# A change to a kernel

A Trainium2 kernel in raw Bass. Each change is traced through the code before it is run; then its result is given, and at the end why.

## The inputs

From the reference program:

~~~python
D_MODEL = 1024
BATCH = 1
SEQ = 256
DEPTH = 2
D_MIX = D_MODEL
MLSTM_HEADS = 4
MLSTM_DQK = D_MODEL // 8
MLSTM_DV = D_MODEL // 8
MLSTM_WIDTH = MLSTM_HEADS * MLSTM_DV
CONV_WIDTH = D_MIX - MLSTM_WIDTH
CONV_K = 3
CHUNK = 64
N_GROUPS = 4
EXPERTS_PER_GROUP = 4
TOP_K = 2
D_EXPERT = D_MODEL // 2
ALPHA = (2 * DEPTH) ** 0.25
BETA = (8 * DEPTH) ** -0.25
LN_EPS = 1e-5
IN_SIZES = (MLSTM_HEADS * MLSTM_DQK, MLSTM_HEADS * MLSTM_DQK, MLSTM_WIDTH, MLSTM_WIDTH,
            MLSTM_HEADS, MLSTM_HEADS, CONV_WIDTH, CONV_WIDTH, CONV_WIDTH)
D_IN = sum(IN_SIZES)
kernel_name = 'hybrid_mlstm_shortconv_hiermoe_deepnorm_adaln'
_drawn_inputs = setup_inputs
def setup_inputs(seed: int = 0) -> dict:
    key = jax.random.key(seed)
    ks = jax.random.split(key, 24)
    nrm = jax.random.normal
    H = MLSTM_HEADS
    G, E, F = N_GROUPS, EXPERTS_PER_GROUP, D_EXPERT
    x = nrm(ks[0], (BATCH, SEQ, D_MODEL), jnp.float32)
    c = nrm(ks[1], (BATCH, D_MODEL), jnp.float32)
    w_ada = nrm(ks[2], (DEPTH, D_MODEL, 6 * D_MODEL)) * (0.2 * D_MODEL ** -0.5)
    b_ada = 0.02 * nrm(ks[3], (DEPTH, 6 * D_MODEL))
    w_in = nrm(ks[4], (DEPTH, D_MODEL, D_IN)) * D_MODEL ** -0.5
    b_i = 0.1 * nrm(ks[5], (DEPTH, H))
    b_f = jnp.linspace(3.0, 6.0, H)[None, :] + 0.1 * nrm(ks[6], (DEPTH, H))
    b_gates = jnp.concatenate([b_i, b_f], axis=-1)
    mh_norm_w = 1.0 + 0.02 * nrm(ks[7], (DEPTH, MLSTM_WIDTH))
    w_conv = nrm(ks[8], (DEPTH, CONV_K, CONV_WIDTH)) * CONV_K ** -0.5
    w_out = nrm(ks[9], (DEPTH, D_MIX, D_MODEL)) * (BETA * D_MIX ** -0.5)
    ln1_g = 1.0 + 0.02 * nrm(ks[10], (DEPTH, D_MODEL))
    ln1_b = 0.02 * nrm(ks[11], (DEPTH, D_MODEL))
    w_grp = nrm(ks[12], (DEPTH, D_MODEL, G)) * D_MODEL ** -0.5
    b_grp = 0.01 * nrm(ks[13], (DEPTH, G))
    w_router = nrm(ks[14], (DEPTH, D_MODEL, G * E)) * D_MODEL ** -0.5
    b_router = 0.01 * nrm(ks[15], (DEPTH, G * E))
    w_gate = nrm(ks[16], (DEPTH, G, E, D_MODEL, F)) * D_MODEL ** -0.5
    w_up = nrm(ks[17], (DEPTH, G, E, D_MODEL, F)) * D_MODEL ** -0.5
    w_down = nrm(ks[18], (DEPTH, G, E, F, D_MODEL)) * (BETA * F ** -0.5)
    ln2_g = 1.0 + 0.02 * nrm(ks[19], (DEPTH, D_MODEL))
    ln2_b = 0.02 * nrm(ks[20], (DEPTH, D_MODEL))
    return {'x': x, 'c': c, 'w_ada': w_ada, 'b_ada': b_ada, 'w_in': w_in, 'b_gates': b_gates,
            'mh_norm_w': mh_norm_w, 'w_conv': w_conv, 'w_out': w_out, 'ln1_g': ln1_g,
            'ln1_b': ln1_b, 'w_grp': w_grp, 'b_grp': b_grp, 'w_router': w_router,
            'b_router': b_router, 'w_gate': w_gate, 'w_up': w_up, 'w_down': w_down,
            'ln2_g': ln2_g, 'ln2_b': ln2_b}
def setup_inputs(seed=0):
    import zlib
    import numpy as np
    out = dict(_drawn_inputs(seed))
    spreads = {}
    factors = {'mh_norm_w': 8.0, 'b_grp': 23.018, 'b_router': 20.486}
    for name, (base, spread) in spreads.items():
        noise = np.random.default_rng([zlib.crc32(name.encode()), seed]).standard_normal(out[name].shape)
        drawn = base * np.exp(spread * noise) if base else spread * noise
        out[name] = jnp.asarray(drawn.astype(out[name].dtype))
    for name, factor in factors.items():
        out[name] = (out[name] * factor).astype(out[name].dtype)
    return out
~~~

## The kernel

This version passes the check below. Parts that the changes do not touch are left out, as marked.

~~~python
from contextlib import ExitStack
import concourse.bass as bass
from concourse import mybir
ACT = mybir.ActivationFunctionType
ALU = mybir.AluOpType
AX = mybir.AxisListType
F32 = mybir.dt.float32
BF16 = mybir.dt.bfloat16
I32 = mybir.dt.int32
P = 128
HEADS = 4
EPS = 1e-5
CAP = 64
MASKED = -1e30
def trunk_kernel(nc, x, c, w_ada, b_ada, w_in, b_gates, mh_norm_w, w_conv, w_out, ln1_g, ln1_b,
                 w_grp, b_grp, w_router, b_router, w_gate, w_up, w_down, ln2_g, ln2_b, out):
    _, SEQ, D = x.shape
    DEPTH = w_in.shape[0]
    G, E, _, F = w_gate.shape[1:]
    T = SEQ // P
    KC = D // P
# ... lines 22 to 25 left out
    EXPERTS = G * E
    PAIRS = EXPERTS // 2
    ROUNDS = SEQ // CAP
    NMOD = 6 * D // P
    ALPHA = float((2 * DEPTH) ** 0.25)
# ... lines 31 to 33 left out
    COLS = 512
    ADA_UNIT = [0, 1, 2, 3, 6, 7, 9, 10, 12, 13, 19, 20]
    PROJ_UNIT = [4, 5, 8, 11, 14, 15, 16]
    WOUT_UNIT = [17, 18]
# ... lines 38 to 46 left out
    with ctx:
        def sb(name, shape, dt=F32):
            return ctx.enter_context(nc.sbuf_tensor(name, shape, dt))
        def sem(name):
            return ctx.enter_context(nc.semaphore(name))
        bank = [ctx.enter_context(nc.psum_tensor(f"bank{i}", [P, COLS], F32)) for i in range(8)]
        ring = [sb(f"ring{i}", [P, KC, COLS]) for i in range(RING)]
        w_gates_sb = sb("w_gates_sb", [P, DEPTH, KC, 8])
# ... lines 55 to 61 stand in the diff
        pick_i = sb("pick_i", [8, HEADS])
        pick_f = sb("pick_f", [8, HEADS])
# ... lines 64 to 70 stand in the diff
        b_ada_col = sb("b_ada_col", [P, DEPTH, NMOD])
        w_conv_col = sb("w_conv_col", [P, DEPTH, 3 * CH])
# ... lines 73 to 76 left out
        gate_row = sb("gate_row", [P, D])
        acc = sb("acc", [P, GATE2 - 4, COLS])
        gate2 = acc[:, 0:2, :].rearrange("p a n -> p (a n)")
        mod = sb("mod", [P, 4, KC])
        part = sb("part", [P, 2, COLS])
        X = sb("X", [P, T, D])
        uT = sb("uT", [P, KC, SEQ])
# ... lines 84 to 90 left out
        mixT = sb("mixT", [P, KC, SEQ])
# ... lines 92 to 103 left out
        den = sb("den", [P, T, HEADS])
# ... lines 105 to 111 stand in the diff
        rstd = sb("rstd", [P, 8])
        nt = sb("nt", [P, 8])
# ... lines 114 to 137 stand in the diff
        flag = sb("flag", [1, DEPTH], I32)
        disp = [ccT[:, i, :].rearrange("p (t s) -> p t s", t=T) for i in range(2)]
        dispw = [ccT[:, 2 + i, :].rearrange("p (t s) -> p t s", t=T) for i in range(2)]
# ... lines 141 to 151 left out
        route_landed = sem("route_landed")
# ... lines 153 to 159 left out
        mod_ready, gate_row_ready = sem("mod_ready"), sem("gate_row_ready")
        xT_ready, uT_act, uT_dve = sem("xT_ready"), sem("uT_act"), sem("uT_dve")
# ... lines 162 to 165 left out
        proj_done, proj_act, proj_dve = sem("proj_done"), sem("proj_act"), sem("proj_dve")
# ... lines 167 to 173 stand in the diff
        dve_step, act_step = sem("dve_step"), sem("act_step")
# ... lines 175 to 194 left out
        main = ExpertSems("")
# ... lines 196 to 210 left out
        def arrived(eng, l, u, more=0):
# ... lines 212 to 218 left out
        def released(eng, l, u):
            if u in ADA_UNIT:
                i = ADA_UNIT.index(u)
                if i in WEIGHED:
                    eng.wait_ge(weighed, 8 * l + i - 3)
                else:
                    eng.wait_ge(ada_sum, ada_turn(l, i) + 1)
# ... lines 226 to 232 stand in the diff
        def expert_released(eng, n, j):
            if j < 4:
                eng.wait_ge((main.gate, main.up)[j // 2], 2 * n + j % 2 + 1)
            else:
                eng.wait_ge(main.down, 3 * n + 2 * (j % 2) + 1)
        def expert_dma(eng, l, p, j, s, signal):
            rows = 4 if j < 4 else 2
            first = (l * EXPERTS + 2 * p) * (rows // 2)
            both = slice(first, first + rows) if isinstance(first, int) else bass.ds(first, rows)
# ... lines 242 to 247 stand in the diff
        def load_gates(eng, l):
            eng.dma_start(b_gates_col[:, l:l + 1], b_gates[l].rearrange("(k a) -> k a", a=1)).then_inc(small_landed[l], 16)
            eng.dma_start(w_gates_sb[:, l, :, :], w_in[l].rearrange("(k p) n -> p k n", p=P)[:, :, COL_GATES:COL_GATES + 8]).then_inc(small_landed[l], 16)
# ... lines 251 to 286 left out
        def _(pool):
            def select(t, pattern, base, cm, op, fill):
                return pool.affine_select(out=t, in_=t, compare_op=op, fill=fill, base=base,
                                          pattern=pattern, channel_multiplier=cm)
# ... lines 291 to 298 left out
            def load_route(i):
                pool.dma_start(b_route_row[:, i, 0:G], b_grp[i].partition_broadcast(P)).then_inc(route_landed, 16)
                pool.dma_start(b_route_row[:, i, G:G + EXPERTS], b_router[i].partition_broadcast(P)).then_inc(route_landed, 16)
                for c in range(0, KC, 2):
                    o = rows_of(c).start
                    for w, n0, n1 in ((w_grp, 0, G), (w_router, G, G + EXPERTS)):
                        pool.dma_start(w_route_sb[:, i, c:c + 2, n0:n1],
                                       w[i, o:o + SEQ, :].rearrange("(p j) n -> p j n", j=2)).then_inc(route_landed, 16)
            pool.memset(ident[:, :], 0.0).then_inc(const_step, 1)
# ... lines 308 to 313 stand in the diff
            pool.memset(pick_negf[:, :], 0.0).then_inc(const_step, 1)
            pool.memset(head_row[:, :, :], 0.0).then_inc(const_step, 1)
            pool.wait_ge(const_step, 9)
            select(ident[:, :], [[-1, P]], 0, 1, ALU.not_equal, 1.0).then_inc(const_step, 1)
# ... lines 318 to 321 left out
            select(causal[:, 0:SEQ], [[1, SEQ]], 0, -1, ALU.is_ge, MASKED).then_inc(const_step, 1)
            select(causal[:, SEQ:SEQ + P], [[1, P]], 0, -1, ALU.is_ge, MASKED).then_inc(const_step, 1)
            select(before[:, :], [[1, P]], 0, -1, ALU.is_gt, 0.0).then_inc(const_step, 1)
            select(pick_i[:, :], [[-1, HEADS]], 0, 1, ALU.not_equal, 1.0).then_inc(const_step, 1)
# ... lines 326 to 334 stand in the diff
            pool.memset(fold[:, :], 0.0).then_inc(const_step, 1)
            for r in range(4):
                pool.wait_ge(const_step, 24 + r)
                select(fold[:, :], [[-1, G + EXPERTS]], -32 * r, 1, ALU.not_equal, 1.0).then_inc(const_step, 1)
# ... lines 339 to 351 left out
        def _(pe):
# ... lines 353 to 362 left out
            def ada_extract(l, i):
                if i in WEIGHED:
                    pe.wait_ge(weighed, 8 * l + i - 3)
                    rows, sums = ones, weighed_sums(i)
                else:
                    pe.wait_ge(ada_part, ada_turn(l, i) + 1)
                    rows, sums = partials, part[:, i % 2, :]
                if i // 2 * 2 in (GATE1, GATE2):
                    last = pe.matmul(bank[4 + i % 2][:, :], rows[:, :], sums, start=True, stop=True)
                else:
                    for q in range(4):
                        cols, to = slice(q * P, (q + 1) * P), 4 * i + q
                        if i >= 4:
                            cols = slice(q // 2 * SEQ + q % 2, (q // 2 + 1) * SEQ, 2)
                            to = 4 * (i - i % 2) + 4 * (q // 2) + 2 * (i % 2) + q % 2
                        last = pe.matmul(bank[6][:, to:to + 1], sums[:, cols],
                                         rows[:, 0:1], start=True, stop=True)
                last.then_inc(ada_ext, 1)
# ... lines 381 to 386 left out
            def transpose_x(ready, value, step, cols):
                for t in range(T):
                    pe.wait_ge(ready, value + t * step)
                    for kc in range(KC):
                        o = (kc % 2) * SEQ + t * P
                        last = pe.transpose(bank[kc // 2][:, o:o + P], X[:, t, cols(kc)], ident[:, :])
                        if kc % 2 and t == T - 1:
                            last.then_inc(xT_ready, 1)
            def wait_block(l, b):
                if b >= 4:
                    if b - 4 < 16:
# ... lines 398 to 409 stand in the diff
                w = ring[slot(l, PROJ_UNIT[u])]
# ... lines 411 to 428 left out
            def gather(S, n, b):
# ... lines 430 to 433 left out
                for kc in range(KC):
                    for t in range(T):
# ... lines 436 to 442 stand in the diff
                    here(h)
# ... lines 444 to 523 left out
            for l in range(DEPTH):
                ada_units(l, 0, 4)
                if l == 0:
# ... lines 527 to 535 stand in the diff
                pe.wait_ge(const_step, 28)
                pe.wait_ge(gates_copied, l + 1)
                pe.matmul(bank[3][0:8, SEQ:2 * SEQ], fold[:, 0:8], quarters[:, :], start=True, stop=True).then_inc(gates_ready, 1)
# ... lines 539 to 572 left out
                proj_channels(l, 6, 20)
# ... lines 574 to 579 stand in the diff
                    for t in range(T):
                        o = (h % 2) * SEQ + t * P
# ... lines 582 to 618 stand in the diff
                pe.transpose(bank[5][0:1, 0:P], pmax[:, :], ident[:, :]).then_inc(pmaxT_done, 1)
                for p in range(PAIRS):
# ... lines 621 to 641 left out
                pe.matmul(bank[0][:, :], zeros[:, 0:P], zeros[:, :], start=False, stop=True,
                          skip_group_check=True).then_inc(y_done, 1)
        @block.scalar
        def _(act):
            steps = [0]
            def link(ins):
                steps[0] += 1
                ins.then_inc(act_step, 1)
                act.wait_ge(act_step, steps[0])
            def ada_copies(l, first, n):
                for i in range(first, first + n):
                    act.wait_ge(ada_sum, ada_turn(l, i) + 1)
# ... lines 654 to 664 stand in the diff
                act.activation(rstd[:, first:first + n], lnv[:, first:first + n], ACT.Exp, scale=-0.5).then_inc(done, 1)
# ... lines 666 to 673 stand in the diff
            def silu(S, n):
# ... lines 675 to 688 left out
            for l in range(DEPTH):
# ... lines 690 to 696 stand in the diff
                for b in range(8):
                    act.wait_ge(proj_done, NBLK * l + b + 1)
                    act.activation((qT, kT)[b // 4][:, b % 4, :], bank[4 + b % 4][:, 0:SEQ], ACT.Copy).then_inc(proj_act, 1)
# ... lines 700 to 718 left out
                for b in range(2):
                    act.wait_ge(hT_done, 2 * l + b + 1)
# ... lines 721 to 729 stand in the diff
                for p in range(PAIRS):
                    n = PAIRS * l + p
# ... lines 732 to 749 left out
        def _(dve):
            steps = [0]
            def link(ins):
# ... lines 753 to 764 stand in the diff
                    link(dve.scalar_tensor_tensor(out=nt[:, first:first + 1], in0=rstd[:, first:first + 1], scalar=var[:, first:first + 1],
                                                  in1=rstd[:, first:first + 1], op0=ALU.mult, op1=ALU.mult))
# ... lines 767 to 781 left out
            def gate_rows(l, which):
                for half in range(2):
                    dve.wait_ge(ada_ext, 12 * l + (4, 10)[which] + half + 1)
                    cols = slice(half * COLS, (half + 1) * COLS)
# ... lines 786 to 794 left out
            def shift_scale(l):
                dve.wait_ge(ada_ext, 12 * l + 10)
# ... lines 797 to 815 stand in the diff
                                                  in1=ln_g[:, :], op0=ALU.subtract, op1=ALU.mult))
                def finish(t):
                    newton(t, 1, rs_ready, T * (2 * l + which) + t + 1)
                    dve.scalar_tensor_tensor(out=X[:, t, :], in0=X[:, t, :], scalar=rstd[:, t:t + 1],
                                             in1=ln_b[:, :], op0=ALU.mult, op1=ALU.add).then_inc(x_ready, 1)
                add(0, 0)
                if which == 0:
                    add(1, 0)
                add(0, 1)
                moments(0)
                centre(0)
                if which == 0:
                    finish(0)
                    add(1, 1)
                else:
                    add(1, 0)
                    finish(0)
                    add(1, 1)
# ... lines 834 to 868 stand in the diff
# ... lines 869 to 888 left out
            for l in range(DEPTH):
                if l == 0:
                    dve.wait_ge(cols_ready, 1)
                    for i in range(DEPTH):
                        dve.tensor_copy(b_ada_col[:, i, 0:3 * KC], bank[7][:, 64 * i:64 * i + 3 * KC])
                        for v in range(2):
                            src = bank[7][:, 192 + 16 * i:208 + 16 * i].rearrange("p (m j v i) -> p v m i j", m=2, j=2, v=2)
# ... lines 896 to 901 left out
                dve.tensor_tensor(mod[:, 0, :], bank[6][:, 0:KC], b_ada_col[:, l, 0:KC], ALU.add)
                last = dve.scalar_tensor_tensor(out=mod[:, 1, :], in0=bank[6][:, KC:2 * KC], scalar=1.0,
# ... lines 904 to 910 stand in the diff
                dve.wait_ge(small_landed[l], 16 * 2)
                link(dve.tensor_scalar(gate_pre, bank[3][0:8, SEQ:2 * SEQ], b_gates_col[:, l:l + 1], None, ALU.add))
# ... lines 913 to 1002 left out
                for i in (GATE2, GATE2 + 1):
# ... lines 1004 to 1059 stand in the diff
                        xg_half(main, n + 1, 1 - b)
# ... lines 1061 to 1067 stand in the diff
                more = dve.value_load(flag[0:1, l:l + 1])
                with dve.If(more != 0):
                    S = over[l]
                    with dve.Fori(0, ROUNDS - 1) as r:
# ... lines 1072 to 1082 stand in the diff
                            down_copy(S, n)
                        dve.wait_ge(S.added, (r + 1) * (PAIRS + 1))
# ... lines 1085 to 1102 left out
~~~

## The check

Each version is built for the chip and then run in the instruction-level simulator with its race detector on. The run must end, and the outputs must be finite and agree with the reference within bounds. A version can fail by a data race, a semaphore race, a deadlock, NaN or inf, wrong values, a read of memory that it has not written, or a refusal by the build. The simulator fills memory that was never written with NaN and refuses most reads of bytes that still belong to an earlier tile.

## Change 1, to the kernel above

~~~diff
--- before.py
+++ after.py
@@ -55,7 +55,10 @@
         w_route_sb = sb("w_route_sb", [P, DEPTH, KC, G + EXPERTS])
         ident = sb("ident", [P, P])
         causal = sb("causal", [P, 3 * P])
-        before = sb("before", [P, P])
+        before = sb("before", [P, P], BF16)
+        all_ones = sb("all_ones", [P, P], BF16)
+        lower = sb("lower", [P, G, G])
+        last_rank = sb("last_rank", [P, G])
         ones = sb("ones", [P, P])
         partials = sb("partials", [P, P])
         fold = sb("fold", [P, G + EXPERTS])
@@ -64,7 +67,6 @@
         pick_negf = sb("pick_negf", [8, HEADS])
         head_row = sb("head_row", [HEADS, HEADS, P])
         slots = sb("slots", [P, CAP])
-        prefer = sb("prefer", [P, G])
         zeros = sb("zeros", [P, COLS], BF16)
         b_gates_col = sb("b_gates_col", [8, DEPTH])
         b_route_row = sb("b_route_row", [P, DEPTH, G + EXPERTS])
@@ -105,7 +107,7 @@
         dmax = sb("dmax", [P, T, HEADS])
         stats_h = sb("stats_h", [P, T * HEADS, 6])
         mv_h = sb("mv_h", [P, T * HEADS, 2])
-        stats = sb("stats", [P, T, 2, 6])
+        stats = sb("stats", [P, T, 4, 6])
         mv = sb("mv", [P, T, 2])
         var = sb("var", [P, 8])
         lnv = sb("lnv", [P, 8])
@@ -114,24 +116,20 @@
         tmp = sb("tmp", [P, COLS])
         quarters = convT
         logit = sb("logit", [P, T, G + EXPERTS])
-        gmax = sb("gmax", [P, T, 1])
-        grp1 = sb("grp1", [P, T, G])
-        ew = sb("ew", [P, T, G, E])
-        sel = sb("sel", [P, T, E])
-        sel2 = sb("sel2", [P, T, E])
-        top1 = sb("top1", [P, T, E])
-        top2 = sb("top2", [P, T, E])
-        m1 = sb("m1", [P, T, 1])
-        m2 = sb("m2", [P, T, 1])
-        sc = sb("sc", [P, T, E])
-        scm = sb("scm", [P, T, 1])
+        ahead = sb("ahead", [P, T * (1 + G), E, E])
+        rank = sb("rank", [P, T * (1 + G), E])
+        behind = sb("behind", [P, T * (1 + G), E])
+        first = sb("first", [P, T, 1 + G, E])
+        two = sb("two", [P, T, 1 + G, E])
+        chosen1 = sb("chosen1", [P, T, G, E])
+        chosen2 = sb("chosen2", [P, T, G, E])
+        best = sb("best", [P, T, 3])
+        tick = sb("tick", [P, 1])
         dif = sb("dif", [P, T, G + 1])
         dexp = sb("dexp", [P, T, G + 1])
         wsum = sb("wsum", [P, T, 3])
-        both = sb("both", [P, T, E])
-        wboth = sb("wboth", [P, T, E])
         comb = sb("comb", [P, T, EXPERTS])
-        mask = sb("mask", [P, T, EXPERTS])
+        mask = sb("mask", [P, T, EXPERTS], BF16)
         pos = sb("pos", [P, T, EXPERTS])
         pmax = sb("pmax", [P, 1])
         pall = sb("pall", [1, 1])
@@ -167,7 +165,7 @@
         score_done, prob_ready, pv_done = sem("score_done"), sem("prob_ready"), sem("pv_done")
         hvar_ready, hrs_ready, h_ready, hT_done, hT_copied = sem("hvar_ready"), sem("hrs_ready"), sem("h_ready"), sem("hT_done"), sem("hT_copied")
         mix_done, var_ready, rs_ready, x_ready = sem("mix_done"), sem("var_ready"), sem("rs_ready"), sem("x_ready")
-        logT_done, logT_copied, logit_done = sem("logT_done"), sem("logT_copied"), sem("logit_done")
+        logT_done, logT_act, logT_dve, logit_done = sem("logT_done"), sem("logT_act"), sem("logT_dve"), sem("logit_done")
         dif_ready, dexp_ready, mask_ready, pos_done = sem("dif_ready"), sem("dexp_ready"), sem("mask_ready"), sem("pos_done")
         pmax_ready, pmaxT_done, flag_ready = sem("pmax_ready"), sem("pmaxT_done"), sem("flag_ready")
         y_done = sem("y_done")
@@ -226,7 +224,7 @@
             elif u in PROJ_UNIT:
                 eng.wait_ge(proj_done, NBLK * l + blocks_before(PROJ_UNIT.index(u)))
             elif u < MOE:
-                eng.wait_ge(mix_done, 4 * l + 2 * WOUT_UNIT.index(u) + 2)
+                eng.wait_ge(mix_done, 5 * l + (2, 5)[WOUT_UNIT.index(u)])
             else:
                 pair, j = divmod(u - MOE, 6)
                 expert_released(eng, PAIRS * l + pair, j)
@@ -242,6 +240,8 @@
             src = (wg_all, wu_all, wd_all)[j // 2][:, both, j % 2, :]
             dst = ring[s][:, :, :].rearrange("p (e r) n -> p e (r n)", e=rows)
             eng.dma_start(dst, src).then_inc(signal, 16)
+        def last_block(t, half):
+            return [slice(0, SEQ), slice(SEQ, COLS)] if t == T - 1 and half == 1 else [slice(0, COLS)]
         def rows_of(c):
             o = c // 2 % 2 * COLS + c // 4 * SEQ
             return slice(o + c % 2, o + SEQ, 2)
@@ -308,6 +308,8 @@
             pool.memset(partials[:, :], 0.0).then_inc(const_step, 1)
             pool.memset(causal[:, :], 0.0).then_inc(const_step, 1)
             pool.memset(before[:, :], 1.0).then_inc(const_step, 1)
+            pool.memset(all_ones[:, :], 1.0)
+            pool.memset(lower[:, :, :], 1.0)
             pool.memset(ones[:, :], 1.0).then_inc(const_step, 1)
             pool.memset(pick_i[:, :], 0.0).then_inc(const_step, 1)
             pool.memset(pick_f[:, :], 0.0).then_inc(const_step, 1)
@@ -326,9 +328,10 @@
             select(pick_f[:, :], [[-1, HEADS]], -HEADS, 1, ALU.not_equal, 1.0).then_inc(const_step, 1)
             select(pick_negf[:, :], [[-1, HEADS]], -HEADS, 1, ALU.not_equal, -1.0).then_inc(const_step, 1)
             select(head_row[:, :, :], [[-1, HEADS], [0, P]], 0, 1, ALU.not_equal, 1.0).then_inc(const_step, 1)
-            pool.iota(slots[:, :], pattern=[[1, CAP]], base=0, channel_multiplier=0,
+            select(lower[:, :, :], [[1, G], [-1, G]], 0, 0, ALU.is_gt, 0.0)
+            pool.iota(slots[:, :], pattern=[[1, CAP]], base=1, channel_multiplier=0,
                       allow_small_or_imprecise_dtypes=True).then_inc(const_step, 1)
-            pool.iota(prefer[:, :], pattern=[[-1, G]], base=G, channel_multiplier=0,
+            pool.iota(last_rank[:, :], pattern=[[1, G]], base=1 - G, channel_multiplier=0,
                       allow_small_or_imprecise_dtypes=True).then_inc(const_step, 1)
             pool.wait_ge(const_step, 23)
             pool.memset(tmp[:, 0:1], 0.0).then_inc(consts, 1)
@@ -398,12 +401,19 @@
                         pe.wait_ge(proj_act, 16 * l + b - 3)
                     else:
                         pe.wait_ge(proj_dve, 8 * l + b - 19)
-            def in_quarters(bk, weights, done):
+            def transpose_half(l, t):
+                pe.wait_ge(x_ready, 2 * T * l + t + 1)
+                for kc in range(KC):
+                    last = pe.transpose(bank[2 * t + kc // 4][:, (kc % 4) * P:(kc % 4 + 1) * P], X[:, t, rows_of(kc)], ident[:, :])
+                    if kc % 2:
+                        last.then_inc(xT_ready, 1)
+            def clear_quarters(bk):
                 pe.matmul(bank[bk][:, 0:SEQ], zeros[:, 0:P], zeros[:, 0:SEQ], start=True, stop=False, skip_group_check=True)
+            def in_quarters(bk, weights, done, tokens=slice(0, SEQ)):
                 n = weights.shape[2]
                 for kc in range(KC):
                     g = kc % 4
-                    last = pe.matmul(bank[bk][32 * g:32 * g + n, 0:SEQ], weights[:, kc, :], uT[:, kc, :], start=False,
+                    last = pe.matmul(bank[bk][32 * g:32 * g + n, tokens], weights[:, kc, :], uT[:, kc, tokens], start=False,
                                      stop=(kc >= 4), tile_position=(0, 32 * g), skip_group_check=True)
                 last.then_inc(done, 1)
             def proj_block(l, u, b0, q):
@@ -436,7 +446,7 @@
                         last = pe.matmul(bank[6 + kc // 4][:, (kc % 4) * P:(kc % 4 + 1) * P],
                                          X[:, t, rows_of(kc)], disp[b][:, t, :],
                                          start=(t == 0), stop=(t == T - 1))
-                    if kc % 4 == 3:
+                    if kc % 2:
                         last.then_inc(S.gath, 1)
             def gate_up(bk, b, s, here, done):
                 for h in range(2):
@@ -527,9 +537,10 @@
                     transpose_x(x_landed, 16 * T, 0, lambda kc: slice(kc * P, (kc + 1) * P))
                 else:
                     transpose_x(x_ready, 2 * T * l - T + 1, 1, lambda kc: slice(kc * P, (kc + 1) * P))
-                pe.wait_ge(uT_act, 8 * l + 4)
+                pe.wait_ge(uT_act, 16 * l + 4)
                 pe.wait_ge(uT_dve, 8 * l + 4)
                 pe.wait_ge(small_landed[l], 16 * 2)
+                clear_quarters(3)
                 in_quarters(3, w_gates_sb[:, l, :, :], gates_done)
                 arrived(pe, l, PROJ_UNIT[0])
                 proj_block(l, 0, 0, 0)
@@ -574,6 +585,8 @@
                 pe.wait_ge(proj_dve, 8 * l + 8)
                 ada_extract(l, GATE1)
                 ada_extract(l, GATE1 + 1)
+                ada_extract(l, 4)
+                ada_extract(l, 5)
                 pe.wait_ge(h_ready, l + 1)
                 pe.wait_ge(gate_row_ready, 4 * l + 2)
                 for h in range(HEADS):
@@ -582,37 +595,42 @@
                         last = pe.transpose(bank[4 + h // 2][:, o:o + P], hb[:, t, h * DK:(h + 1) * DK], ident[:, :])
                     if h % 2:
                         last.then_inc(hT_done, 1)
+                ada_extract(l, 8)
+                ada_extract(l, 9)
                 pe.wait_ge(hT_copied, 2 * (l + 1))
                 for half in range(2):
                     arrived(pe, l, WOUT_UNIT[half])
                     w = ring[slot(l, WOUT_UNIT[half])]
                     for t in range(T):
-                        for kc in range(KC):
-                            last = pe.matmul(bank[2 * t + half][:, :], mixT[:, kc, t * P:(t + 1) * P], w[:, kc, :],
-                                             start=(kc == 0), stop=(kc == KC - 1))
-                        last.then_inc(mix_done, 1)
-                for i in (4, 5, 8, 9):
-                    ada_extract(l, i)
-                pe.wait_ge(x_ready, 2 * T * l + T)
-                transpose_x(x_ready, 2 * T * l + 1, 1, rows_of)
-                pe.wait_ge(uT_act, 8 * l + 8)
+                        for cols in last_block(t, half):
+                            for kc in range(KC):
+                                last = pe.matmul(bank[2 * t + half][:, cols], mixT[:, kc, t * P:(t + 1) * P], w[:, kc, cols],
+                                                 start=(kc == 0), stop=(kc == KC - 1))
+                            last.then_inc(mix_done, 1)
+                transpose_half(l, 0)
+                pe.wait_ge(mod_ready, 2 * l + 2)
+                clear_quarters(6)
+                pe.wait_ge(uT_act, 16 * l + 12)
+                pe.wait_ge(route_landed, 16 * 10 * DEPTH)
+                in_quarters(6, w_route_sb[:, l, :, :], logT_done, slice(0, P))
+                transpose_half(l, 1)
+                pe.wait_ge(logT_act, l + 1)
+                pe.matmul(bank[6][:, SEQ:SEQ + G + EXPERTS], quarters[:, 0:P], fold[:, :], start=True, stop=True)
+                pe.wait_ge(uT_act, 16 * l + 16)
                 pe.wait_ge(uT_dve, 8 * l + 8)
-                pe.wait_ge(route_landed, 16 * 10 * DEPTH)
-                in_quarters(6, w_route_sb[:, l, :, :], logT_done)
+                in_quarters(6, w_route_sb[:, l, :, :], logT_done, slice(P, SEQ))
+                pe.wait_ge(logT_dve, l + 1)
+                pe.matmul(bank[6][:, SEQ + 32:SEQ + 32 + G + EXPERTS], quarters[:, P:SEQ],
+                          fold[:, :], start=True, stop=True).then_inc(logit_done, 1)
                 for b in range(4):
                     pe.matmul(bank[b][:, :], zeros[:, 0:P], zeros[:, :], start=True, stop=False, skip_group_check=True)
-                pe.wait_ge(logT_copied, l + 1)
-                for t in range(T):
-                    last = pe.matmul(bank[6][:, SEQ + 32 * t:SEQ + 32 * t + G + EXPERTS], quarters[:, t * P:(t + 1) * P],
-                                     fold[:, :], start=True, stop=True)
-                last.then_inc(logit_done, 1)
-                pe.wait_ge(mask_ready, l + 1)
-                pe.matmul(bank[6][:, 0:EXPERTS], before[:, :], mask[:, 0, :], start=True, stop=True)
-                pe.matmul(bank[6][:, EXPERTS:2 * EXPERTS], ones[:, :], mask[:, 0, :], start=True, stop=False)
-                pe.matmul(bank[6][:, EXPERTS:2 * EXPERTS], before[:, :], mask[:, 1, :],
-                          start=False, stop=True).then_inc(pos_done, 1)
                 ada_extract(l, GATE2)
                 ada_extract(l, GATE2 + 1)
+                pe.wait_ge(mask_ready, l + 1)
+                pe.matmul(bank[6][:, 0:2 * EXPERTS], before[:, :], mask[:, :, :].rearrange("p t e -> p (t e)"),
+                          start=True, stop=False, skip_group_check=True)
+                pe.matmul(bank[6][:, EXPERTS:2 * EXPERTS], all_ones[:, :], mask[:, 0, :],
+                          start=False, stop=True, skip_group_check=True).then_inc(pos_done, 1)
                 gather(main, PAIRS * l, 0)
                 pe.wait_ge(gate_row_ready, 4 * l + 4)
                 pe.wait_ge(pmax_ready, l + 1)
@@ -654,11 +672,16 @@
                     if 12 * l + i >= 2:
                         act.wait_ge(ada_ext, 12 * l + i - 1)
                     act.activation(part[:, i % 2, :], bank[4 + i % 2][:, :], ACT.Copy).then_inc(ada_part, 1)
-            def modulate(l, which):
+            def modulate_in(l):
                 for kc in (2, 3, 6, 7):
-                    act.wait_ge(xT_ready, 8 * l + 4 * which + kc // 2 + 1)
+                    act.wait_ge(xT_ready, 12 * l + kc // 2 + 1)
                     act.activation(uT[:, kc, :], bank[kc // 2][:, (kc % 2) * SEQ:(kc % 2 + 1) * SEQ], ACT.Identity,
-                                   bias=mod[:, 2 * which, kc:kc + 1], scale=mod[:, 2 * which + 1, kc:kc + 1]).then_inc(uT_act, 1)
+                                   bias=mod[:, 0, kc:kc + 1], scale=mod[:, 1, kc:kc + 1]).then_inc(uT_act, 1)
+            def modulate_half(l, t, chunks):
+                for kc in chunks:
+                    act.wait_ge(xT_ready, 12 * l + 4 + 4 * t + kc // 2 + 1)
+                    act.activation(uT[:, kc, t * P:(t + 1) * P], bank[2 * t + kc // 4][:, (kc % 4) * P:(kc % 4 + 1) * P], ACT.Identity,
+                                   bias=mod[:, 2, kc:kc + 1], scale=mod[:, 3, kc:kc + 1]).then_inc(uT_act, 1)
             def rsqrt(first, n, ready, value, done):
                 act.wait_ge(ready, value)
                 link(act.activation(lnv[:, first:first + n], var[:, first:first + n], ACT.Ln))
@@ -666,8 +689,9 @@
             def ln_rsqrt(l, which, t):
                 rsqrt(t, 1, var_ready, T * (2 * l + which) + t + 1, rs_ready)
             def xg_half(S, n, b):
-                act.wait_ge(S.gath, 2 * n + 1)
                 for kc in range(4):
+                    if kc % 2 == 0:
+                        act.wait_ge(S.gath, 4 * n + kc // 2 + 1)
                     last = act.activation(xg[b][:, kc, :], bank[6][:, kc * P:(kc + 1) * P], ACT.Identity,
                                           bias=mod[:, 2, kc:kc + 1], scale=mod[:, 3, kc:kc + 1])
                 last.then_inc(S.xg_act, 1)
@@ -690,7 +714,7 @@
                 done = T if l else 0
                 ada_copies(l, done, 4 - done)
                 act.wait_ge(mod_ready, 2 * l + 1)
-                modulate(l, 0)
+                modulate_in(l)
                 act.wait_ge(neg_ready, l + 1)
                 link(act.activation(gate_ln, gate_neg, ACT.Exp))
                 act.activation(gate_ln, gate_ln, ACT.Ln, bias=1.0).then_inc(ln_ready, 1)
@@ -721,9 +745,13 @@
                     act.activation(mixT[:, 2 * b:2 * b + 2, :], bank[4 + b][:, :].rearrange("p (h s) -> p h s", h=2),
                                    ACT.Copy).then_inc(hT_copied, 1)
                 ln_rsqrt(l, 0, 0)
+                act.wait_ge(mod_ready, 2 * l + 2)
+                modulate_half(l, 0, range(4))
                 ln_rsqrt(l, 0, 1)
-                act.wait_ge(mod_ready, 2 * l + 2)
-                modulate(l, 1)
+                modulate_half(l, 0, range(4, KC))
+                act.wait_ge(logT_done, 2 * l + 1)
+                act.activation(quarters[:, 0:P], bank[6][:, 0:P], ACT.Copy).then_inc(logT_act, 1)
+                modulate_half(l, 1, range(4))
                 act.wait_ge(dif_ready, l + 1)
                 act.activation(dexp[:, :, :], dif[:, :, :], ACT.Exp).then_inc(dexp_ready, 1)
                 xg_half(main, PAIRS * l, 0)
@@ -753,12 +781,16 @@
                 steps[0] += 1
                 ins.then_inc(dve_step, 1)
                 dve.wait_ge(dve_step, steps[0])
-            def modulate(l, which):
+            def modulate_in(l):
                 for kc in (0, 1, 4, 5):
-                    dve.wait_ge(xT_ready, 8 * l + 4 * which + kc // 2 + 1)
+                    dve.wait_ge(xT_ready, 12 * l + kc // 2 + 1)
                     dve.tensor_scalar(uT[:, kc, :], bank[kc // 2][:, (kc % 2) * SEQ:(kc % 2 + 1) * SEQ],
-                                      mod[:, 2 * which + 1, kc:kc + 1], mod[:, 2 * which, kc:kc + 1],
-                                      ALU.mult, ALU.add).then_inc(uT_dve, 1)
+                                      mod[:, 1, kc:kc + 1], mod[:, 0, kc:kc + 1], ALU.mult, ALU.add).then_inc(uT_dve, 1)
+            def modulate_half(l, t, chunks):
+                for kc in chunks:
+                    dve.wait_ge(xT_ready, 12 * l + 4 + 4 * t + kc // 2 + 1)
+                    dve.tensor_scalar(uT[:, kc, t * P:(t + 1) * P], bank[2 * t + kc // 4][:, (kc % 4) * P:(kc % 4 + 1) * P],
+                                      mod[:, 3, kc:kc + 1], mod[:, 2, kc:kc + 1], ALU.mult, ALU.add).then_inc(uT_dve, 1)
             def newton(first, n, ready, value):
                 dve.wait_ge(ready, value)
                 if n == 1:
@@ -797,19 +829,30 @@
                 dve.tensor_tensor(mod[:, 2, :], bank[6][:, 2 * KC:3 * KC], b_ada_col[:, l, 3 * KC:4 * KC], ALU.add)
                 dve.scalar_tensor_tensor(out=mod[:, 3, :], in0=bank[6][:, 4 * KC:5 * KC], scalar=1.0,
                                          in1=b_ada_col[:, l, 4 * KC:5 * KC], op0=ALU.add, op1=ALU.add).then_inc(mod_ready, 1)
-            def residual_norm(l, which, between=None):
+            def residual_norm(l, which):
                 def add(t, half):
+                    blocks = [slice(0, COLS)]
                     if which == 0:
-                        dve.wait_ge(mix_done, 4 * l + 2 * half + t + 1)
+                        blocks = last_block(t, half)
                     elif half == 0 and t == 0:
                         dve.wait_ge(y_done, l + 1)
-                    cols = slice(half * COLS, (half + 1) * COLS)
-                    link(dve.tensor_tensor(tmp[:, :], bank[2 * t + half][:, :], gate_row[:, cols], ALU.mult))
-                    link(dve.scalar_tensor_tensor(out=X[:, t, cols], in0=X[:, t, cols], scalar=ALPHA,
-                                                  in1=tmp[:, :], op0=ALU.mult, op1=ALU.add))
-                    link(dve.bn_stats(stats[:, t, half, :], X[:, t, cols]))
+                    for i, cols in enumerate(blocks):
+                        if which == 0:
+                            dve.wait_ge(mix_done, 5 * l + 2 * half + t + i + 1)
+                        to = slice(half * COLS + cols.start, half * COLS + cols.stop)
+                        n = cols.stop - cols.start
+                        link(dve.tensor_tensor(tmp[:, 0:n], bank[2 * t + half][:, cols], gate_row[:, to], ALU.mult))
+                        link(dve.scalar_tensor_tensor(out=X[:, t, to], in0=X[:, t, to], scalar=ALPHA,
+                                                      in1=tmp[:, 0:n], op0=ALU.mult, op1=ALU.add))
+                        if which == 0 and t == T - 1:
+                            for q in range(to.start // SEQ, to.stop // SEQ):
+                                last = dve.bn_stats(stats[:, t, q, :], X[:, t, q * SEQ:(q + 1) * SEQ])
+                        else:
+                            last = dve.bn_stats(stats[:, t, half, :], X[:, t, to])
+                        link(last)
                 def moments(t):
-                    link(dve.bn_aggr(mv[:, t, :], stats[:, t, :, :].rearrange("p a b -> p (a b)")))
+                    n = 4 if which == 0 and t == T - 1 else 2
+                    link(dve.bn_aggr(mv[:, t, :], stats[:, t, 0:n, :].rearrange("p a b -> p (a b)")))
                     dve.tensor_scalar(var[:, t:t + 1], mv[:, t, 1:2], EPS, None, ALU.add).then_inc(var_ready, 1)
                 def centre(t):
                     link(dve.scalar_tensor_tensor(out=X[:, t, :], in0=X[:, t, :], scalar=mv[:, t, 0:1],
@@ -834,35 +877,24 @@
                 moments(1)
                 centre(1)
                 finish(1)
-                if between:
-                    between()
-                    dve.wait_ge(mod_ready, 2 * l + 2)
-            def first_of(value, biggest, chosen):
-                link(dve.tensor_tensor(sc[:, :, :], value, biggest.to_broadcast([P, T, E]), ALU.is_equal))
-                link(dve.tensor_tensor(sc[:, :, :], sc[:, :, :], prefer[:, :].unsqueeze(1).to_broadcast([P, T, E]), ALU.mult))
-                link(dve.tensor_reduce(scm[:, :, :], sc[:, :, :], AX.X, ALU.max))
-                link(dve.tensor_tensor(chosen, sc[:, :, :], scm[:, :, :].to_broadcast([P, T, E]), ALU.is_equal))
-            def halves(e0):
-                for j in range(2):
-                    e = e0 + j
-                    yield slice(CAP * j, CAP * (j + 1)), slice(e, e + 1) if isinstance(e, int) else bass.ds(e, 1)
             def build_disp(S, e0, b):
-                for half, e in halves(e0):
-                    for t in range(T):
-                        last = dve.tensor_scalar(disp[b][:, t, half], slots[:, :], pos[:, t, e], None, ALU.is_equal)
-                last.then_inc(S.disp, 1)
-            def build_dispw(S, e0, b):
-                for half, e in halves(e0):
-                    for t in range(T):
-                        last = dve.tensor_scalar(dispw[b][:, t, half], slots[:, :], pos[:, t, e], comb[:, t, e],
-                                                 ALU.is_equal, ALU.mult)
-                last.then_inc(S.dispw, 1)
-            def build(S, e0, b):
+                two_of = slice(e0, e0 + 2) if isinstance(e0, int) else bass.ds(e0, 2)
+                dve.tensor_tensor(disp[b][:, :, :].rearrange("p t (e s) -> p t e s", e=2),
+                                  slots[:, :].unsqueeze(1).unsqueeze(1).to_broadcast([P, T, 2, CAP]),
+                                  pos[:, :, two_of].unsqueeze(3).to_broadcast([P, T, 2, CAP]), ALU.is_equal).then_inc(S.disp, 1)
+            def build_dispw(S, n, e0, b):
+                two_of = slice(e0, e0 + 2) if isinstance(e0, int) else bass.ds(e0, 2)
+                dve.wait_ge(S.disp, n + 1)
+                dve.tensor_tensor(dispw[b][:, :, :].rearrange("p t (e s) -> p t e s", e=2),
+                                  disp[b][:, :, :].rearrange("p t (e s) -> p t e s", e=2),
+                                  comb[:, :, two_of].unsqueeze(3).to_broadcast([P, T, 2, CAP]), ALU.mult).then_inc(S.dispw, 1)
+            def build(S, n, e0, b):
                 build_disp(S, e0, b)
-                build_dispw(S, e0, b)
+                build_dispw(S, n, e0, b)
             def xg_half(S, n, b):
-                dve.wait_ge(S.gath, 2 * n + 2)
                 for kc in range(4, KC):
+                    if kc % 2 == 0:
+                        dve.wait_ge(S.gath, 4 * n + kc // 2 + 1)
                     last = dve.tensor_scalar(xg[b][:, kc, :], bank[7][:, (kc - 4) * P:(kc - 3) * P], mod[:, 3, kc:kc + 1],
                                              mod[:, 2, kc:kc + 1], ALU.mult, ALU.add)
                 last.then_inc(S.xg_dve, 1)
@@ -904,7 +936,7 @@
                                                 in1=b_ada_col[:, l, KC:2 * KC], op0=ALU.add, op1=ALU.add)
                 last.then_inc(mod_ready, 1)
                 dve.wait_ge(mod_ready, 2 * l + 1)
-                modulate(l, 0)
+                modulate_in(l)
                 dve.wait_ge(gates_done, l + 1)
                 dve.tensor_copy(quarters[:, :], bank[3][:, 0:SEQ]).then_inc(gates_copied, 1)
                 dve.wait_ge(gates_ready, l + 1)
@@ -1004,56 +1036,65 @@
                     dve.wait_ge(ada_ext, 12 * l + 4)
                     ada_weigh(l, i)
                 dve.wait_ge(gate_row_ready, 4 * l + 2)
-                residual_norm(l, 0, between=lambda: shift_scale(l))
-                modulate(l, 1)
-                dve.wait_ge(logT_done, l + 1)
-                dve.tensor_copy(quarters[:, :], bank[6][:, 0:SEQ]).then_inc(logT_copied, 1)
+                shift_scale(l)
+                residual_norm(l, 0)
+                modulate_half(l, 1, range(4, KC))
+                dve.wait_ge(logT_done, 2 * l + 2)
+                dve.tensor_copy(quarters[:, P:SEQ], bank[6][:, P:SEQ]).then_inc(logT_dve, 1)
                 dve.wait_ge(logit_done, l + 1)
                 dve.wait_ge(route_landed, 16 * 10 * DEPTH)
                 link(dve.tensor_tensor(logit[:, :, :], bank[6][:, SEQ:SEQ + 64].rearrange("p (t c) -> p t c", t=T)[:, :, 0:G + EXPERTS],
                                        b_route_row[:, l:l + 1, :].to_broadcast([P, T, G + EXPERTS]), ALU.add))
                 gl = logit[:, :, 0:G]
-                el = logit[:, :, G:G + EXPERTS].rearrange("p t (g e) -> p t g e", g=G)
-                link(dve.tensor_reduce(gmax[:, :, :], gl, AX.X, ALU.max))
-                dve.tensor_tensor(dif[:, :, 0:G], gl, gmax[:, :, :].to_broadcast([P, T, G]), ALU.subtract)
-                first_of(gl, gmax[:, :, :], grp1[:, :, :])
-                link(dve.tensor_tensor(ew[:, :, :, :], el, grp1[:, :, :].unsqueeze(3).to_broadcast([P, T, G, E]), ALU.mult))
-                link(dve.tensor_reduce(sel[:, :, :], ew[:, :, :, :].rearrange("p t g e -> p t e g"), AX.X, ALU.add))
-                link(dve.tensor_reduce(m1[:, :, :], sel[:, :, :], AX.X, ALU.max))
-                first_of(sel[:, :, :], m1[:, :, :], top1[:, :, :])
-                link(dve.scalar_tensor_tensor(out=sel2[:, :, :], in0=top1[:, :, :], scalar=MASKED, in1=sel[:, :, :],
-                                              op0=ALU.mult, op1=ALU.add))
-                link(dve.tensor_reduce(m2[:, :, :], sel2[:, :, :], AX.X, ALU.max))
-                dve.tensor_tensor(dif[:, :, G:G + 1], m2[:, :, :], m1[:, :, :], ALU.subtract).then_inc(dif_ready, 1)
-                first_of(sel2[:, :, :], m2[:, :, :], top2[:, :, :])
-                link(dve.tensor_tensor(both[:, :, :], top1[:, :, :], top2[:, :, :], ALU.add))
-                dve.tensor_tensor(mask[:, :, :].rearrange("p t (g e) -> p t g e", g=G),
-                                  both[:, :, :].unsqueeze(2).to_broadcast([P, T, G, E]),
-                                  grp1[:, :, :].unsqueeze(3).to_broadcast([P, T, G, E]), ALU.mult).then_inc(mask_ready, 1)
+                el = logit[:, :, G:G + EXPERTS]
+                rows = logit[:, :, :].rearrange("p t (n e) -> p (t n) e", e=E)
+                N = T * (1 + G)
+                link(dve.tensor_tensor(ahead[:, :, :, :], rows.unsqueeze(2).to_broadcast([P, N, E, E]),
+                                       rows.unsqueeze(3).to_broadcast([P, N, E, E]), ALU.is_ge))
+                link(dve.tensor_tensor(ahead[:, :, :, :], ahead[:, :, :, :],
+                                       lower[:, :, :].unsqueeze(1).to_broadcast([P, N, E, E]), ALU.mult))
+                dve.tensor_reduce(rank[:, :, :], ahead[:, :, :, :], AX.X, ALU.add)
+                link(dve.tensor_reduce(behind[:, :, :], ahead[:, :, :, :].rearrange("p n i j -> p n j i"), AX.X, ALU.add))
+                link(dve.tensor_tensor(rank[:, :, :], rank[:, :, :], behind[:, :, :], ALU.subtract))
+                want = last_rank[:, :].unsqueeze(1).to_broadcast([P, N, E])
+                dve.scalar_tensor_tensor(out=two[:, :, :, :].rearrange("p t n e -> p (t n) e"), in0=rank[:, :, :], scalar=-1.0,
+                                         in1=want, op0=ALU.add, op1=ALU.is_le)
+                link(dve.tensor_tensor(first[:, :, :, :].rearrange("p t n e -> p (t n) e"), rank[:, :, :], want, ALU.is_equal))
+                group = first[:, :, 0, :].unsqueeze(3).to_broadcast([P, T, G, E])
+                dve.tensor_tensor(mask[:, :, :].rearrange("p t (g e) -> p t g e", g=G), two[:, :, 1:1 + G, :], group,
+                                  ALU.mult).then_inc(mask_ready, 1)
+                dve.wait_ge(mask_ready, l + 1)
+                dve.tensor_tensor(chosen1[:, :, :, :], first[:, :, 1:1 + G, :], group, ALU.mult)
+                link(dve.tensor_reduce(best[:, :, 0:1], gl, AX.X, ALU.max))
+                dve.tensor_tensor(dif[:, :, 0:G], gl, best[:, :, 0:1].to_broadcast([P, T, G]), ALU.subtract)
+                link(dve.tensor_tensor(chosen2[:, :, :, :], mask[:, :, :].rearrange("p t (g e) -> p t g e", g=G),
+                                       chosen1[:, :, :, :], ALU.subtract))
                 dve.wait_ge(pos_done, l + 1)
                 link(dve.scalar_tensor_tensor(out=pos[:, :, :], in0=bank[6][:, 0:2 * EXPERTS].rearrange("p (t e) -> p t e", t=T),
                                               scalar=1.0, in1=mask[:, :, :], op0=ALU.add, op1=ALU.mult))
-                link(dve.tensor_scalar(pos[:, :, :], pos[:, :, :], -1.0, None, ALU.add))
+                build_disp(main, 0, 0)
                 dve.tensor_reduce(pmax[:, :], pos[:, :, :].rearrange("p t e -> p (t e)"), AX.X, ALU.max).then_inc(pmax_ready, 1)
-                build_disp(main, 0, 0)
                 gate_rows(l, 1)
+                scored = ahead[:, 0:2 * T * 2, :, :].rearrange("p (t v n) i j -> p t v (n i j)", t=T, v=2)[:, :, :, 0:EXPERTS]
+                flat = lambda a: a[:, :, :, :].rearrange("p t g e -> p t (g e)")
+                dve.tensor_tensor(scored[:, :, 0, :], el, flat(chosen1), ALU.mult)
+                link(dve.tensor_tensor(scored[:, :, 1, :], el, flat(chosen2), ALU.mult))
+                link(dve.tensor_reduce(best[:, :, 1:3], scored, AX.X, ALU.add))
+                dve.tensor_tensor(dif[:, :, G:G + 1], best[:, :, 2:3], best[:, :, 1:2], ALU.subtract).then_inc(dif_ready, 1)
+                xg_half(main, PAIRS * l, 0)
+                dve.wait_ge(pmaxT_done, l + 1)
+                link(dve.tensor_reduce(pall[:, :], bank[5][0:1, 0:P], AX.X, ALU.max))
+                dve.tensor_scalar(flag[:, l:l + 1], pall[:, :], float(CAP), None, ALU.is_gt).then_inc(flag_ready, 1)
                 dve.wait_ge(dexp_ready, l + 1)
                 dve.tensor_reduce(wsum[:, :, 0:1], dexp[:, :, 0:G], AX.X, ALU.add)
                 link(dve.tensor_scalar(wsum[:, :, 1:2], dexp[:, :, G:G + 1], 1.0, None, ALU.add))
                 link(dve.tensor_tensor(wsum[:, :, 0:1], wsum[:, :, 0:1], wsum[:, :, 1:2], ALU.mult))
                 link(dve.reciprocal(wsum[:, :, 0:1], wsum[:, :, 0:1]))
-                link(dve.tensor_tensor(wboth[:, :, :], top2[:, :, :], dexp[:, :, G:G + 1].to_broadcast([P, T, E]), ALU.mult))
-                link(dve.tensor_tensor(wboth[:, :, :], wboth[:, :, :], top1[:, :, :], ALU.add))
-                link(dve.tensor_tensor(wboth[:, :, :], wboth[:, :, :], wsum[:, :, 0:1].to_broadcast([P, T, E]), ALU.mult))
-                link(dve.tensor_tensor(comb[:, :, :].rearrange("p t (g e) -> p t g e", g=G),
-                                       wboth[:, :, :].unsqueeze(2).to_broadcast([P, T, G, E]),
-                                       grp1[:, :, :].unsqueeze(3).to_broadcast([P, T, G, E]), ALU.mult))
-                build_dispw(main, 0, 0)
-                xg_half(main, PAIRS * l, 0)
-                dve.wait_ge(pmaxT_done, l + 1)
-                link(dve.tensor_reduce(pall[:, :], bank[5][0:1, 0:P], AX.X, ALU.max))
-                dve.tensor_scalar(flag[:, l:l + 1], pall[:, :], float(CAP), None, ALU.is_ge).then_inc(flag_ready, 1)
-                build(main, 2, 1)
+                link(dve.tensor_tensor(comb[:, :, :], flat(chosen2), dexp[:, :, G:G + 1].to_broadcast([P, T, EXPERTS]), ALU.mult))
+                link(dve.tensor_tensor(comb[:, :, :], comb[:, :, :], flat(chosen1), ALU.add))
+                link(dve.tensor_tensor(comb[:, :, :], comb[:, :, :], wsum[:, :, 0:1].to_broadcast([P, T, EXPERTS]), ALU.mult))
+                build_dispw(main, PAIRS * l, 0, 0)
+                build(main, PAIRS * l + 1, 2, 1)
                 for p in range(PAIRS):
                     n, b = PAIRS * l + p, p % 2
                     if p + 1 < PAIRS:
@@ -1061,7 +1102,7 @@
                     hidden(main, n)
                     combine_copy(main, n, b)
                     if p + 2 < PAIRS:
-                        build(main, 2 * p + 4, b)
+                        build(main, n + 2, 2 * p + 4, b)
                     down_copy(main, n)
                     if p == 1:
                         gate_row_2(l)
@@ -1072,11 +1113,11 @@
                         dve.wait_ge(S.disp, r * PAIRS)
                         dve.tensor_scalar(pos[:, :, :], pos[:, :, :], -float(CAP), None, ALU.add).then_inc(S.added, 1)
                         dve.wait_ge(S.added, (r + 1) * (PAIRS + 1) - PAIRS)
-                        dve.memset(scm[:, :, :], 0.0)
+                        dve.memset(tick[:, :], 0.0)
                         with dve.Fori(0, PAIRS) as p:
                             n = r * PAIRS + p
                             dve.wait_ge(S.cT, n)
-                            build(S, 2 * p, 0)
+                            build(S, n, 2 * p, 0)
                             xg_half(S, n, 0)
                             hidden(S, n)
                             combine_copy(S, n, 0)
~~~

### Trace

1. The diff, in order.
- Tables: `before` becomes BF16. `all_ones`, `lower`, `last_rank` are new and `prefer` goes.
- `stats` widens to 4 groups. Routing scratch is replaced by `ahead`, `rank`, `behind`, `first`, `two`, `chosen1/2`, `best`, `tick`. `mask` becomes BF16.
- `logT_copied` splits into `logT_act` and `logT_dve`. `mix_done` becomes 5 per layer.
- Pool: two memsets, one select, changed iotas.
- PE: `transpose_half`, `clear_quarters`, token-sliced `in_quarters`, `gath` every two chunks, extracts moved, a split mix block, position matmuls.
- ACT and DVE: `modulate_in`, `modulate_half`, an ACT copy of half of `quarters`.
- DVE: `shift_scale` moved, rank routing, one-based `pos`, `dispw` built from `disp`, new order around `xg_half`.

2. Constants. Are the new tables written before use? `all_ones` and `lower` are memset without an increment, but the counted `ones` memset follows and `const_step` 9 is awaited before any select. Each Pool core reads only its own partitions. The `lower` select sits before two counted iotas, so 23 and 28 keep their totals. PE's `wait_ge(const_step, 28)` precedes `gates_ready`, which DVE awaits before routing, so `lower` and `last_rank` are in place.

3. `mix_done`. PE order in layer 0: half 0 gives t0=1, t1=2; half 1 gives t0=3, t1=4 then 5. The wait `5*l + 2*half + t + i + 1` gives 1, 2, 3, then 4 and 5. Layer 1 adds 5. Ring release uses 2 and 5. Counts agree.

4. `stats`. For t=1, half 0 fills q=0,1; the blocks 512:768 and 768:1024 fill q=2 and q=3. `moments(1)` reads four groups of 256; t=0 reads two. For `which == 1` both use two. Nothing unwritten is read.

5. `xT_ready` grows 4+4+4=12. Half t, chunk kc waits `12l+4+4t+kc//2+1`: for t=0 it is 5..8, for t=1 it is 9..12. `uT_act` gains 4+8+4=16, `uT_dve` 4+4=8. PE waits 4/4, then 12, then 16/8. All match.

6. Does the interleaving deadlock? PE transposes t=0 after `x_ready` 4l+1, from `finish(0)`. ACT modulates chunks 0..3, then serves `ln_rsqrt(l,0,1)`, whose `var_ready` DVE raises without needing that work. ACT then finishes 4..7, reaching 12, and PE proceeds. `shift_scale` waits 12l+10: 4 extracts, 2 gates, then 4, 5, 8, 9. The hT transposes between them need only `h_ready` and `gate_row_ready`, both earlier on DVE. No cycle.

7. Bank 6 during extracts 4 and 5, now before `h_ready`: PE has awaited `proj_dve` 8l+8, the last projection block. The attention bank choices are left out, so nothing is charged there. `clear_quarters(6)` waits `mod_ready` 2l+2, after DVE's reads.

8. Written bits in bank 6. The first fold matmul at column 256 has `start=True`, which by the Trainium skill's PSUM page clears bits across the bank, not data. Does this spoil token half 1? Its kc 0..3 overwrite in four different quadrants and set the bits; kc 4..7 accumulate on them. Rows outside the 20 keep the zeros of `clear_quarters`. Half 0 was already copied by ACT (`logT_act`). The second fold leaves the first's data. The final position matmul writes 32 columns, then adds `all_ones` into 16:32 with bits set. Correct.

9. `quarters` aliases `convT`. ACT writes it after `logT_done` 2l+1, which follows PE's wait on DVE's `mod_ready`, later than the convolution. PE reads columns 0:128 after `logT_act`, 128:256 after `logT_dve`. Next layer's DVE rewrite follows `logit_done`. Ordered.

10. Ranking. `ahead[i][j]` is row_j >= row_i kept for j<i. `rank - behind` equals true rank + i - 3. `last_rank` is i-3, so equality marks rank 0; subtracting 1 and testing `is_le` marks rank 0 or 1. Ties choose the lower index, as `prefer` did. "`N`=10 rows of 4 fit the 20 logits of each of the two `t`, each group's four contiguous." Operands have at most three free dimensions.

11. `scored` views ahead[0:8] as t=2, v=2, n=2, 32 columns cut to 16, and is written after its old use. best[2]-best[1] is second minus first. `comb` multiplies as before. BF16 holds the 0/1 mask exactly; its sums are in fp32 PSUM.

12. Positions. Selected `pos` is 1-based, unselected is 0; `slots` runs 1..64. A count of 64 stays unflagged, and 65 sets `is_gt`; subtracting 64 makes it 1 in the overflow round. `build_dispw` waits `disp` n+1: 1 for n=0, 2 for n=1, n+3 at a middle build of n+2, matching prior builds. In overflow, `pos` is read only by `build_disp` and by the subtraction of 64 itself.

13. `gath` gains 4 per gather: ACT waits 4n+1, 4n+2; DVE 4n+3, 4n+4. DVE's `dif_ready` precedes its `xg_half`, so ACT's `dexp` is not starved. PE performs GATE2 extracts before waiting on the mask, so `gate_rows(l,1)` finds 12l+12. The `pmax` handshake remains reachable.

14. Bank sharing. ACT reads bank 0 columns 0:128 while PE may transpose into 256:384; likewise `gath` after two chunks, and bank 3 read in its first half while PE writes the second. Byte ranges are disjoint and each is awaited. The Trainium skill's PSUM page warns that the chip raises a collision for any same-bank, same-quadrant overlap of two engines, disjoint columns included. That hazard is real on silicon; whether the simulator's detector works by bank or by bytes is not settled by the printed code.

15. Weighing. Counts, bits, indices and arithmetic close everywhere. The riskiest new access is ACT's read of bank 0 beside PE's later transposes. The line `if kc % 2: last.then_inc(xT_ready, 1)` orders its bytes but not its bank. A pass is the likelier forecast, with a PSUM conflict as the main alternative.

Verdict before the run: it passes the check (chance of passing: 66 in 100).

### Result

The version failed with a data race.

~~~text
PsumBankConflict: PSUM bank conflict (core 0): DVE READ(bank3) and the earlier PE WRITE(bank3) both use PSUM bank 3, partitions 0-31, and nothing orders them: the earlier instruction is PE instruction #376 and engine DVE is only synchronized with PE instructions through #368.
Prior Instruction I-1015 :  PE Matmult out=[dt.float32@bank3_set+256:[[512, 128], [1, 256]]] in=[dt.float32@ring0_set+3840:[[4096, 128], [1, 256]], dt.float32@mixT_set+1920:[[2048, 128], [1, 128]]] start_tensor_calc=False stop_tensor_calc=True tile_size=(128, 128) tile_position=(0, 0)  update:S[mix_done]++1
Current Instruction I-4277 : DVE TensorTensor wait:S[mix_done]>=4 out=[dt.float32@tmp_set:[[512, 128], [1, 256]]] in=[dt.float32@bank3_set:[[512, 128], [1, 256]], dt.float32@gate_row_set+512:[[1024, 128], [1, 256]]] op=AluOpType.mult  update:S[dve_step]++1
~~~

## Trying a fix

Step 14 found this: at `mix_done` >= 4 DVE reads bank 3 columns 0:256, synchronized through PE #368, while PE #376 writes bank 3 from column 256. The pieces need separate banks; bank 4 is free after `hT_copied`. The `xT_ready` and `gath` waits share the slip and need complete banks.

~~~diff
--- before.py
+++ after.py
@@ -605,5 +605,5 @@
                         for cols in last_block(t, half):
                             for kc in range(KC):
-                                last = pe.matmul(bank[2 * t + half][:, cols], mixT[:, kc, t * P:(t + 1) * P], w[:, kc, cols],
+                                last = pe.matmul(bank[4 if cols.start else 2 * t + half][:, cols], mixT[:, kc, t * P:(t + 1) * P], w[:, kc, cols],
                                                  start=(kc == 0), stop=(kc == KC - 1))
                             last.then_inc(mix_done, 1)
@@ -680,5 +680,5 @@
             def modulate_half(l, t, chunks):
                 for kc in chunks:
-                    act.wait_ge(xT_ready, 12 * l + 4 + 4 * t + kc // 2 + 1)
+                    act.wait_ge(xT_ready, 12 * l + 4 + 4 * t + 2 * (kc // 4) + 2)
                     act.activation(uT[:, kc, t * P:(t + 1) * P], bank[2 * t + kc // 4][:, (kc % 4) * P:(kc % 4 + 1) * P], ACT.Identity,
                                    bias=mod[:, 2, kc:kc + 1], scale=mod[:, 3, kc:kc + 1]).then_inc(uT_act, 1)
@@ -690,7 +690,6 @@
                 rsqrt(t, 1, var_ready, T * (2 * l + which) + t + 1, rs_ready)
             def xg_half(S, n, b):
+                act.wait_ge(S.gath, 4 * n + 2)
                 for kc in range(4):
-                    if kc % 2 == 0:
-                        act.wait_ge(S.gath, 4 * n + kc // 2 + 1)
                     last = act.activation(xg[b][:, kc, :], bank[6][:, kc * P:(kc + 1) * P], ACT.Identity,
                                           bias=mod[:, 2, kc:kc + 1], scale=mod[:, 3, kc:kc + 1])
@@ -789,5 +788,5 @@
             def modulate_half(l, t, chunks):
                 for kc in chunks:
-                    dve.wait_ge(xT_ready, 12 * l + 4 + 4 * t + kc // 2 + 1)
+                    dve.wait_ge(xT_ready, 12 * l + 4 + 4 * t + 2 * (kc // 4) + 2)
                     dve.tensor_scalar(uT[:, kc, t * P:(t + 1) * P], bank[2 * t + kc // 4][:, (kc % 4) * P:(kc % 4 + 1) * P],
                                       mod[:, 3, kc:kc + 1], mod[:, 2, kc:kc + 1], ALU.mult, ALU.add).then_inc(uT_dve, 1)
@@ -842,5 +841,5 @@
                         to = slice(half * COLS + cols.start, half * COLS + cols.stop)
                         n = cols.stop - cols.start
-                        link(dve.tensor_tensor(tmp[:, 0:n], bank[2 * t + half][:, cols], gate_row[:, to], ALU.mult))
+                        link(dve.tensor_tensor(tmp[:, 0:n], bank[4 if cols.start else 2 * t + half][:, cols], gate_row[:, to], ALU.mult))
                         link(dve.scalar_tensor_tensor(out=X[:, t, to], in0=X[:, t, to], scalar=ALPHA,
                                                       in1=tmp[:, 0:n], op0=ALU.mult, op1=ALU.add))
@@ -893,7 +892,6 @@
                 build_dispw(S, n, e0, b)
             def xg_half(S, n, b):
+                dve.wait_ge(S.gath, 4 * n + 4)
                 for kc in range(4, KC):
-                    if kc % 2 == 0:
-                        dve.wait_ge(S.gath, 4 * n + kc // 2 + 1)
                     last = dve.tensor_scalar(xg[b][:, kc, :], bank[7][:, (kc - 4) * P:(kc - 3) * P], mod[:, 3, kc:kc + 1],
                                              mod[:, 2, kc:kc + 1], ALU.mult, ALU.add)
~~~

The last mix piece goes to bank 4, so bank 3 is complete at count 4. Bank 4 is next written by the `GATE2` extract, after `logT_dve`, which follows DVE's read. The `xT_ready` waits become +2 and +4 per half, and the `gath` waits 4n+2 and 4n+4; no increment changes. The main risk is a second fault in the new routing, or in left-out lines that use `gath` or bank 6. A pass is somewhat likelier. Chance of passing: 70 in 100.

The patched version passed the check.

The pass confirms that the patched version no longer meets the check's bank conflict; it was not run on a chip. The patch cures the fault. The early read of the first piece of the last mix block stays. Separate banks are not the only way to order this pair: a wait for `mix_done` 5l+5 before that read would also do it, but would give up the early read. What it gives up is the start on half a bank after `xT_ready` and `gath`: the mid-bank increments under `if kc % 2` remain, but no printed wait stops at them. No run tested those waits alone, so the need for them is not proven by a run.

## Why change 1 failed

The deciding rule is in the message and in the Trainium skill's PSUM page: two engines must be ordered by bank and quadrant, not by address. Before the change, one `mix_done` came after all the matmuls into a bank, and `gath` came at `kc % 4 == 3`.

A chip would be exposed too (not run). The same page reports a collision error and wrong read data for overlapping PE writes and VectorE reads, even at disjoint columns.

The trace in hindsight. Step 14 reached the place and did not settle it. It wrote "bank 3 read in its first half while PE writes the second" and "Byte ranges are disjoint and each is awaited". It then cited the rule that disjoint columns still collide, but left the checker's unit open. Step 15 turned that open point into a forecast of a pass, and named bank 0 as the riskiest access instead.

Step 3 checked only the counts. It did not ask what PE issues between 4 and 5.

Step 14's other two pairs are the same fault. `if kc % 2` in `transpose_half` and in `gather` signals, at chunks 1 and 5, with half a bank still to be written. The patched version keeps these increments and moves the waits to the count at which the bank is complete. The failing run stopped before showing either pair.

To carry over. When a change signals a reader partway through a PSUM bank, list what the producer writes to that bank after the increment. A disjoint column range does not order two engines in the same bank and quadrant.
